# Redistribution of the start-up work of the first FFN group: x transposes, weight low parts and unit order across PE, ACT, DVE and GpSimd

A Trainium2 kernel in raw Bass, reviewed for correctness before it was run.

## The reference

~~~python
import math
import jax, jax.numpy as jnp
from jax import lax
import numpy as np
D_MODEL = 2048
BATCH = 1
SEQ = 256
DEPTH = 1
MIX_WIDTH = D_MODEL
GROUP_DIM = 128
CONV_WIDTH = MIX_WIDTH // 2
GM_WIDTH = MIX_WIDTH - CONV_WIDTH
CONV_GROUPS = CONV_WIDTH // GROUP_DIM
GM_HEADS = GM_WIDTH // GROUP_DIM
CONV_K = 3
CHUNK = 128
D_FF = 256 * math.ceil(8 * D_MODEL / 3 / 256)
N_MEM = 256
XA_HEADS = 4
XA_HEAD_DIM = D_MODEL // XA_HEADS
IN_COLS = 3 * CONV_WIDTH + 2 * GM_WIDTH
EPS = 1e-6
kernel_name = "hybrid_conv_gmlp_macaron_xattn"
def _rmsnorm(x, g):
    x32 = x.astype(jnp.float32)
    y = x32 * lax.rsqrt(jnp.mean(x32 * x32, axis=-1, keepdims=True) + EPS)
    return (y * g.astype(jnp.float32)).astype(x.dtype)
def _swiglu(x, w_in, w_out):
    gate, up = jnp.split(x @ w_in, 2, axis=-1)
    return (jax.nn.silu(gate) * up) @ w_out
def _causal_dwconv(z, conv_w, conv_b):
    s = z.shape[1]
    zp = jnp.pad(z, ((0, 0), (CONV_K - 1, 0), (0, 0)))
    y = conv_b + conv_w[CONV_K - 1] * z
    for k in range(CONV_K - 1):
        y = y + conv_w[k] * zp[:, k:k + s]
    return y
def _spatial_gating(u, v, g_v, w_s, b_s):
    b, s, _ = v.shape
    vh = v.reshape(b, s // CHUNK, CHUNK, GM_HEADS, GROUP_DIM)
    vh = _rmsnorm(vh, g_v.reshape(GM_HEADS, GROUP_DIM))
    mask = jnp.tril(jnp.ones((CHUNK, CHUNK), dtype=bool))
    w = jnp.where(mask[None], w_s, jnp.zeros_like(w_s)).astype(vh.dtype)
    sg = jnp.einsum('hts,bnshc->bnthc', w, vh) + b_s.T[None, None, :, :, None].astype(vh.dtype)
    return u * sg.reshape(b, s, GM_WIDTH)
def _cross_attention(n, mem_n, w_q, w_k, w_v, w_o):
    b, s, _ = n.shape
    m = mem_n.shape[1]
    q = (n @ w_q).reshape(b, s, XA_HEADS, XA_HEAD_DIM)
    k = (mem_n @ w_k).reshape(b, m, XA_HEADS, XA_HEAD_DIM)
    v = (mem_n @ w_v).reshape(b, m, XA_HEADS, XA_HEAD_DIM)
    scores = jnp.einsum('bshd,bmhd->bhsm', q, k).astype(jnp.float32) * (XA_HEAD_DIM ** -0.5)
    p = jax.nn.softmax(scores, axis=-1).astype(q.dtype)
    o = jnp.einsum('bhsm,bmhd->bshd', p, v).reshape(b, s, XA_HEADS * XA_HEAD_DIM)
    return o @ w_o
def setup_inputs(seed: int = 0) -> dict:
    key = jax.random.key(seed)
    ks = jax.random.split(key, 32)
    f32 = jnp.float32
    def w(k, shape, fan_in):
        return jax.random.normal(k, shape, f32) * (fan_in ** -0.5)
    def gain(k, shape):
        return 1.0 + 0.1 * jax.random.normal(k, shape, f32)
    L = DEPTH
    return {
        "x": jax.random.normal(ks[0], (BATCH, SEQ, D_MODEL), f32),
        "mem": jax.random.normal(ks[1], (BATCH, N_MEM, D_MODEL), f32),
        "g_ffn1": gain(ks[2], (L, D_MODEL)),
        "w_ffn1_in": w(ks[3], (L, D_MODEL, 2 * D_FF), D_MODEL),
        "w_ffn1_out": w(ks[4], (L, D_FF, D_MODEL), D_FF),
        "g_mix": gain(ks[5], (L, D_MODEL)),
        "w_mix_in": w(ks[6], (L, D_MODEL, IN_COLS), D_MODEL),
        "conv_w": w(ks[7], (L, CONV_K, CONV_WIDTH), CONV_K),
        "conv_b": 0.01 * jax.random.normal(ks[8], (L, CONV_WIDTH), f32),
        "g_gm_v": gain(ks[9], (L, GM_WIDTH)),
        "w_spatial": w(ks[10], (L, GM_HEADS, CHUNK, CHUNK), CHUNK),
        "b_spatial": 1.0 + 0.1 * jax.random.normal(ks[11], (L, GM_HEADS, CHUNK), f32),
        "w_mix_out": w(ks[12], (L, MIX_WIDTH, D_MODEL), MIX_WIDTH),
        "g_xattn": gain(ks[13], (L, D_MODEL)),
        "g_mem": gain(ks[14], (L, D_MODEL)),
        "w_xq": w(ks[15], (L, D_MODEL, D_MODEL), D_MODEL),
        "w_xk": w(ks[16], (L, D_MODEL, D_MODEL), D_MODEL),
        "w_xv": w(ks[17], (L, D_MODEL, D_MODEL), D_MODEL),
        "w_xo": w(ks[18], (L, D_MODEL, D_MODEL), D_MODEL),
        "g_ffn2": gain(ks[19], (L, D_MODEL)),
        "w_ffn2_in": w(ks[20], (L, D_MODEL, 2 * D_FF), D_MODEL),
        "w_ffn2_out": w(ks[21], (L, D_FF, D_MODEL), D_FF),
        "g_final": gain(ks[22], (D_MODEL,)),
    }
def reference(x, mem, g_ffn1, w_ffn1_in, w_ffn1_out, g_mix, w_mix_in, conv_w, conv_b,
              g_gm_v, w_spatial, b_spatial, w_mix_out, g_xattn, g_mem, w_xq, w_xk, w_xv,
              w_xo, g_ffn2, w_ffn2_in, w_ffn2_out, g_final):
    h = x
    splits = [CONV_WIDTH, 2 * CONV_WIDTH, 3 * CONV_WIDTH, 3 * CONV_WIDTH + GM_WIDTH]
    for l in range(DEPTH):
        h = h + 0.5 * _swiglu(_rmsnorm(h, g_ffn1[l]), w_ffn1_in[l], w_ffn1_out[l])
        z = _rmsnorm(h, g_mix[l]) @ w_mix_in[l]
        gate_b, gate_c, h_c, u, v = jnp.split(z, splits, axis=-1)
        y_conv = gate_b * _causal_dwconv(gate_c * h_c, conv_w[l], conv_b[l])
        y_gm = _spatial_gating(u, v, g_gm_v[l], w_spatial[l], b_spatial[l])
        h = h + jnp.concatenate([y_conv, y_gm], axis=-1) @ w_mix_out[l]
        h = h + _cross_attention(_rmsnorm(h, g_xattn[l]), _rmsnorm(mem, g_mem[l]),
                                 w_xq[l], w_xk[l], w_xv[l], w_xo[l])
        h = h + 0.5 * _swiglu(_rmsnorm(h, g_ffn2[l]), w_ffn2_in[l], w_ffn2_out[l])
    return _rmsnorm(h, g_final)
_drawn_inputs = setup_inputs
def setup_inputs(seed=0):
    import zlib
    import numpy as np
    out = dict(_drawn_inputs(seed))
    spreads = {}
    factors = {'conv_b': 8.0, 'g_xattn': 8.0, 'g_mem': 5.592, 'g_ffn2': 7.575}
    for name, (base, spread) in spreads.items():
        noise = np.random.default_rng([zlib.crc32(name.encode()), seed]).standard_normal(out[name].shape)
        drawn = base * np.exp(spread * noise) if base else spread * noise
        out[name] = __import__('jax').numpy.asarray(drawn.astype(out[name].dtype))
    for name, factor in factors.items():
        out[name] = (out[name] * factor).astype(out[name].dtype)
    return out
~~~

## The kernel before

This version passed the check below.

Parts that the change does not touch are left out, as marked.

~~~python
from contextlib import ExitStack
import concourse.bass as bass
from concourse import mybir
ALU = mybir.AluOpType
ACT = mybir.ActivationFunctionType
AX_X = mybir.AxisListType.X
F32 = mybir.dt.float32
F32R = mybir.dt.float32r
P = 128
TOK = 2
SEQ = TOK * P
Q = 32
BLK = 512
GW = 2 * BLK
SETW = 4 * BLK
RAW = 7
RING = 5
LATE = 13
EPS = 1e-6
XA_HEADS = 4
X_PARTS = ((0, 1), (1, 2), (2, 4), (4, 8), (8, 12), (12, 16))
def starts(steps):
    at, n = {}, 0
    for name, k in steps:
        at[name] = n
        n += k
    return at
def build(nc, x, mem, g_ffn1, w_ffn1_in, w_ffn1_out, g_mix, w_mix_in, conv_w, conv_b, g_gm_v, w_spatial, b_spatial,
          w_mix_out, g_xattn, g_mem, w_xq, w_xk, w_xv, w_xo, g_ffn2, w_ffn2_in, w_ffn2_out, g_final, out):
    D = x.shape[2]
    KD = D // P
    FF = w_ffn1_out.shape[1]
    KF = FF // P
    FG = FF // BLK
    HEADS = w_spatial.shape[1]
    HALF = GW // P
    HD = D // XA_HEADS
    DT = HD // P
    SCALE = float(HD) ** -0.5
    assert FG % 2 == 1 and D == 2 * GW and HEADS == HALF
    groups = [(f"ffn1_in{g}", KD) for g in range(FG)] + [("ffn1_out0", KF), ("ffn1_out1", KF)]
    groups += [(n, KD) for n in ("C", "H", "B", "V", "U", "mix_out0", "mix_out1", "q0", "q1", "k0", "k1", "v0", "v1",
                                 "xo0", "xo1")]
    groups += [(f"ffn2_in{g}", KD) for g in range(FG)] + [("ffn2_out0", KF), ("ffn2_out1", KF)]
    UNIT0 = starts(groups)
    UNITS = dict(groups)
    SET = {name: i % 2 for i, (name, _) in enumerate(groups)}
    def done(group):
        return UNIT0[group] + UNITS[group]
    pool_units = [*range(UNIT0["ffn1_in0"] + 7, UNIT0["ffn1_in0"] + 15, 2), *range(UNIT0["mix_out0"] + 5, done("mix_out0"), 2),
                  *range(UNIT0["mix_out1"] + 1, done("mix_out1"), 2), *range(UNIT0["q0"] + 5, UNIT0["q0"] + 13, 2),
                  *(UNIT0[name] + k for name in ("k1", "v0") for k in (5, 7, 8, 10, 12, 14))]
    LOW = {}
    for n in range(done("ffn2_out1")):
        LOW[n] = sum(m <= n for m in pool_units) if n in pool_units else n + 1 - sum(m < n for m in pool_units)
    f1 = [(f"ffn1_in{g}", 2) for g in range(FG)]
    f2 = [(f"ffn2_in{g}", 2) for g in range(FG)]
    TURN = starts([("x0", 4), ("x1", 4)] + f1 + [("ffn1_out0", 4), ("ffn1_out1", 4), ("H", 4), ("B", 4),
                  ("U", 4), ("mix_out0", 4), ("mix_out1", 4), ("q0", 4), ("q1", 4),
                  ("k0", 4), ("p0", 2), ("k1", 4), ("p1", 2), ("xo0", 4), ("xo1", 4)] + f2)
    HI = starts([("x0", 4), ("x1", 4)] + f1 + [("ffn1_out0", 4), ("ffn1_out1", 4), ("U", 4), ("mix_out0", 4),
                ("mix_out1", 4), ("q0", 4), ("q1", 4), ("k0", 4), ("p0", 2), ("k1", 4),
                ("p1", 2), ("pv0", 4), ("pv1", 4), ("xo0", 4), ("xo1", 4)] + f2)
    TAKEN = starts([("x0", 4), ("x1", 4)] + f1 + [("ffn1_out0", 4), ("ffn1_out1", 4), ("U", 4),
                   ("mix_out0", 4), ("mix_out1", 4), ("q0", 4), ("q1", 4), ("k0", 4),
                   ("p0", 2), ("k1", 4), ("p1", 2), ("pv0", 4), ("pv1", 4), ("xo0", 4), ("xo1", 4)] + f2)
    STAGED = starts([(f"ffn1_in{g}", 2) for g in range(FG)] + [(n, 2) for n in (
        "ffn1_out0", "ffn1_out1", "H", "B", "U", "mix_out0", "mix_out1", "q0", "q1", "k0", "k1", "xo0", "xo1")]
        + [(f"ffn2_in{g}", 2) for g in range(FG)] + [("ffn2_out0", 2), ("ffn2_out1", 2 * TOK + 1)])
    SQUARED = starts([(n, 2) for n in ("x0", "x1", "ffn1_out0", "ffn1_out1", "mix_out0", "mix_out1", "mem0", "mem1",
                                       "xo0", "xo1", "ffn2_out0")] + [("ffn2_out1", 2 * TOK + 1)])
    NORM = starts([(n, 1) for n in ("x", "ffn1", "v", "mix", "mem", "xo", "final0", "final1")])
    BASE = (nc.sbuf_base + 31) // 32 * 32
    KB = 1024
    PITCH = 256
    place = {"at": BASE}
    def lane(at, to):
# ... lines 78 to 87 left out
    LANE = place["at"] % PITCH
# ... lines 89 to 137 left out
    assert big + 2 * KF * KB <= nc.sbuf_usable_end
    vectors = [("g_ffn1", g_ffn1[0], KD), ("g_mix", g_mix[0], KD), ("g_xattn", g_xattn[0], KD), ("g_mem", g_mem[0], KD),
               ("g_ffn2", g_ffn2[0], KD), ("conv_w", conv_w[0].rearrange("k c -> (k c)"), 3 * HALF),
               ("conv_b", conv_b[0], HALF), ("b_spatial", b_spatial[0].rearrange("h t -> (h t)"), HEADS)]
    ROW = starts([(n, k) for n, _, k in vectors])
    NROWS = sum(k for _, _, k in vectors)
    def col(name, k):
        return cols[:, ROW[name] + k:ROW[name] + k + 1]
    with ExitStack() as ctx:
        def sem(name):
            return ctx.enter_context(nc.semaphore(name))
        ps = ctx.enter_context(nc.psum_tensor("ps", [P, 2 * SETW], F32))
# ... lines 150 to 156 left out
        staged = sem("staged")
        turned = sem("turned")
        hi_taken = sem("hi_taken")
        taken = sem("taken")
# ... lines 161 to 166 left out
        act_step = sem("act_step")
        x_loaded = [sem(f"x_loaded{i}") for i in range(len(X_PARTS))]
        half_loaded = sem("half_loaded")
        first_half = sem("first_half")
# ... lines 171 to 219 left out
        def _(sp):
# ... lines 221 to 240 left out
            def load_x(i):
                part = slice(X_PARTS[i][0] * P, X_PARTS[i][1] * P)
                sp.dma_start(h[:, :, part], xv[:, :, part]).then_inc(x_loaded[i], 16)
            load_x(0)
            sp.dma_start(raw[:, 0, 0:BLK], first(0)[:, 0, :]).then_inc(half_loaded, 16)
# ... lines 246 to 265 left out
            load_pair("q", w_xq, KD)
            load_pair("k", w_xk, KD)
            load_pair("v", w_xv, KD)
            load_pair("xo", w_xo, KD)
            sp.wait_ge(pv_done, 8)
            sp.dma_start(g_fin[:, :], g_final.partition_broadcast(P)).then_inc(gfin_loaded, 16)
            load_ffn_in(2, w_ffn2_in)
            load_pair("ffn2_out", w_ffn2_out, KF)
            ov = out[0].rearrange("(t p) n -> p t n", p=P)
            for c in range(2):
                sp.wait_ge(out_ready[c], 1)
                sp.dma_start(ov[:, 0, c * GW:(c + 1) * GW], h[:, 0, c * GW:(c + 1) * GW]).then_inc(out_stored, 16)
            for c in (0, 1, 3):
                sp.wait_ge(end_ready[c], 1)
                sp.dma_start(ov[:, 1, c * BLK:(c + 1) * BLK], h[:, 1, c * BLK:(c + 1) * BLK]).then_inc(out_stored, 16)
            sp.wait_ge(out_stored, 16 * 6)
        @block.gpsimd
        def _(pool):
            pool.memset(ident[:, :], 0.0).then_inc(ident_zero, 1)
            pool.wait_ge(ident_zero, 1)
            pool.affine_select(out=ident[:, :], in_=ident[:, :], compare_op=ALU.not_equal, fill=1.0, base=0,
                               pattern=[[-1, P]], channel_multiplier=1).then_inc(ident_ready, 1)
            def low_units(units):
                for u in units:
                    pool.wait_ge(hi_ready, u + 1)
                    nc.gpsimd.tensor_tensor(w_lo[:, u % RAW, :], raw[:, u % RAW, :], w_hi[:, u % RING, :].bitcast(F32),
                                            ALU.subtract).then_inc(lo_pool, 1)
            low_units(pool_units[:4])
            pool.wait_ge(ws_loaded, 16)
            pool.affine_select(out=ws[:, :, :], in_=ws[:, :, :], compare_op=ALU.is_ge, fill=0.0, base=0,
                               pattern=[[0, HEADS], [-1, P]], channel_multiplier=1).then_inc(ws_masked, 1)
            low_units(pool_units[4:])
            pool.wait_ge(staged, STAGED["ffn2_out1"] + 3)
            nc.gpsimd.tensor_tensor(stage[:, 1, 0:BLK], h[:, 1, GW:GW + BLK], g_fin[:, GW:GW + BLK],
                                    ALU.mult).then_inc(gained_pool, 1)
        @block.scalar
        def _(act):
            def hi_units(unit0, k0, k1):
                for k in range(k0, k1):
                    u = unit0 + k
                    act.wait_ge(raw_loaded[u % RAW], 16 * (u // RAW + 1))
                    if u >= RING:
                        act.wait_ge(unit_used, u - RING + 1)
                    nc.scalar.activation(w_hi[:, u % RING, :], raw[:, u % RAW, :], ACT.Copy).then_inc(hi_ready, 1)
            def hi_scaled(dst, k0, g, s, name, b0=0, b1=4):
                for b in range(b0, b1):
                    act.wait_ge(turned, TURN[name] + b + 1)
                    for j in range(2):
                        k = 2 * b + j
                        ins = nc.scalar.activation(dst[:, k0 + k, :], bank(s, k * SEQ, SEQ), ACT.Copy, scale=col(g, k0 + k))
                    ins.then_inc(hi_taken, 1)
            def hi_mem(c, k0, k1):
                act.wait_ge(mem_turned, c + 1)
                for k in range(c * HALF + k0, c * HALF + k1):
                    nc.scalar.activation(memT_hi[:, k, :], memT_nat[:, k, :], ACT.Copy,
                                         scale=col("g_mem", k)).then_inc(mem_hi, 1)
            def hi_plain(dst, k0, s, banks, ready, first, b0=0):
                for b in range(banks):
                    act.wait_ge(ready, first + b + 1)
# ... lines 325 to 354 left out
            def ffn_in(f, norm):
                u0 = UNIT0[f"ffn{f}_in0"]
                act.wait_ge(rstd_ready, NORM[norm] + 1)
                for i in range(FG // 2):
                    for j in range(2):
# ... lines 360 to 362 left out
                        hi_units(unit0, 4, 11)
                        hi_plain(hidT_hi, i * 8 + 4 * j, j, 2, turned, i * 4 + (TURN[f"ffn{f}_in0"] + 2 * j))
                        hi_units(unit0, 11, KD)
            def ffn_out(f):
                last = f"ffn{f}_in{FG - 1}"
                u0 = UNIT0[f"ffn{f}_out0"]
                hi_units(u0, 0, 4)
                silu(SET[last], u0)
                hi_units(u0, 4, 11)
                hi_plain(hidT_hi, 4 * (FG - 1), SET[last], 2, turned, TURN[last])
                hi_units(u0, 11, KF)
            def load_rows(name, v, k, landed):
                act.dma_start(rows[ROW[name]:ROW[name] + k, :], v.rearrange("(r c) -> r c", c=P)).then_inc(landed, 16)
            load_rows(*vectors[0], gain_loaded)
            act.wait_ge(ident_ready, 1)
            nc.scalar.activation(small[:, 3, 0:1], ident[:, 0:1], ACT.Copy)
            act.wait_ge(cols_ready, 1)
            act.wait_ge(tile_turned, 1)
            nc.scalar.activation(xT_hi[:, 0, :], bank(1, 0, SEQ), ACT.Copy, scale=col("g_ffn1", 0)).then_inc(tile_hi, 1)
            act.wait_ge(half_loaded, 16)
            nc.scalar.activation(w_hi[:, 0, 0:BLK], raw[:, 0, 0:BLK], ACT.Copy).then_inc(first_half, 1)
            act.wait_ge(raw_loaded[0], 16)
            nc.scalar.activation(w_hi[:, 0, BLK:GW], raw[:, 0, BLK:GW], ACT.Copy).then_inc(hi_ready, 1)
            act.wait_ge(turned, TURN["x0"] + 1)
            nc.scalar.activation(xT_hi[:, 1, :], bank(1, 7 * SEQ, SEQ), ACT.Copy, scale=col("g_ffn1", 1)).then_inc(hi_taken, 1)
            hi_units(0, 1, 3)
            hi_scaled(xT_hi, 0, "g_ffn1", 1, "x0", 1, 2)
            hi_units(0, 3, 4)
            hi_scaled(xT_hi, 0, "g_ffn1", 1, "x0", 2, 4)
            hi_units(0, 4, 6)
            hi_scaled(xT_hi, HALF, "g_ffn1", 1, "x1", 0, 2)
            hi_units(0, 6, 9)
            squares(h, 0, "x0")
            for k, (v0, v1) in ((9, (1, 3)), (10, (3, 5)), (11, (5, len(vectors)))):
                hi_units(0, k, k + 1)
                for v in vectors[v0:v1]:
                    load_rows(*v, rows_loaded)
            hi_scaled(xT_hi, HALF, "g_ffn1", 1, "x1", 2, 4)
            hi_units(0, 12, 13)
            squares(h, 1, "x1")
            root("x", TOK)
            hi_units(0, 13, KD)
            act.dma_start(ws[:, :, :], w_spatial[0].rearrange("h t s -> t h s")).then_inc(ws_loaded, 16)
            act.dma_start(g_v[:, :], g_gm_v[0].partition_broadcast(P)).then_inc(gv_loaded, 16)
            ffn_in(1, "x")
            ffn_out(1)
            u = UNIT0["ffn1_out1"]
            resid("ffn1_out0", 0, xT_hi, "g_mix", u, SET["ffn1_out0"], LATE)
            hi_units(u, LATE, KF)
            u = UNIT0["C"]
            resid_turned("ffn1_out1", 1, xT_hi, "g_mix", u, SET["ffn1_out1"])
            hi_units(u, 12, 14)
            root("ffn1", TOK)
            hi_units(u, 14, KD)
            u = UNIT0["H"]
            hi_units(u, 0, 4)
            act.wait_ge(unit_used, done("C"))
            act.wait_ge(rstd_ready, NORM["ffn1"] + 1)
            for t in range(TOK):
# ... lines 422 to 426 left out
            for b in range(4):
                act.wait_ge(turned, TURN["H"] + b + 1)
                nc.scalar.activation(zT[:, 2 * b:2 * b + 2, :].rearrange("p k t -> p (k t)"), bank(SET["H"], b * BLK, BLK),
                                     ACT.Copy)
# ... lines 431 to 440 left out
            hi_units(u, 0, 4)
            act.wait_ge(unit_used, done("V"))
            for t in range(TOK):
                nc.scalar.activation(v_buf[:, t, :], bank(SET["V"], t * GW, GW), ACT.Copy,
# ... lines 445 to 457 left out
            hi_units(u, 14, KD)
            u = UNIT0["mix_out0"]
            hi_units(u, 0, 10)
            hi_plain(yT_hi, HALF, SET["U"], 4, turned, TURN["U"])
            hi_units(u, 10, KD)
            u = UNIT0["mix_out1"]
            hi_units(u, 0, 6)
            act.wait_ge(staged, STAGED["mix_out0"] + TOK)
            squares(h, 0, "mix_out0")
            hi_units(u, 6, LATE + 1)
            hi_scaled(xT_hi, 0, "g_xattn", SET["mix_out0"], "mix_out0")
            hi_units(u, LATE + 1, KD)
            u = UNIT0["q0"]
# ... lines 471 to 487 left out
            hi_units(u, 8, 14)
            hi_plain(qT_hi, 0, SET["q0"], 4, turned, TURN["q0"])
            hi_units(u, 14, 15)
            root("mem", TOK)
# ... lines 492 to 497 left out
            hi_units(u, 4, 14)
            hi_plain(qT_hi, HALF, SET["q1"], 4, turned, TURN["q1"])
            hi_units(u, 14, KD)
            for pair, running in enumerate(("k1", "v0")):
                u = UNIT0[running]
                s = SET[f"k{pair}"]
                hi_units(u, 0, 11)
                hi_plain(kT_hi, pair * HALF, s, 4, turned, TURN[f"k{pair}"])
                hi_units(u, 11, 13)
                act.wait_ge(nbias_ready, pair + 1)
# ... lines 508 to 513 left out
                hi_units(u, 13, KD)
                hi_plain(pT_hi, 4 * pair, s, 2, turned, TURN[f"p{pair}"], b0=2)
            for pair, running in enumerate(("v1", "xo0")):
                u = UNIT0[running]
                s = SET[f"v{pair}"]
                hi_units(u, 0, 4)
                act.wait_ge(unit_used, done(f"v{pair}"))
                act.wait_ge(rstd_ready, NORM["mem"] + 1)
                for t in range(TOK):
# ... lines 523 to 541 left out
            hi_units(u, 4, KF)
            def end_square(n, t, c0, c1, part):
                act.wait_ge(staged, STAGED["ffn2_out1"] + n + 1)
                act.wait_ge(squared, SQUARED["ffn2_out1"] + n)
                nc.scalar.activation(scratch[:, 0:c1 - c0], h[:, t, c0:c1], ACT.Square,
                                     accum_out=ssq_end[:, t, part:part + 1]).then_inc(squared, 1)
            def end_root(t, n, part):
                act.wait_ge(ms_ready, NORM[f"final{t}"] + 1)
                act.wait_ge(squared, SQUARED["ffn2_out1"] + n + 1)
                nc.scalar.activation(small[:, 1, 0:1], ssq_end[:, t, part:part + 1], ACT.Sqrt, scale=1.0 / D,
                                     bias=ms_part[:, t:t + 1]).then_inc(root_ready, 1)
            nc.scalar.activation(small[:, 1, 0:1], ident[:, 0:1], ACT.Sqrt)
# ... lines 554 to 571 left out
        def _(dve):
# ... lines 573 to 577 left out
            def lo_units(unit0, k0, k1):
                for k in range(k0, k1):
# ... lines 580 to 583 left out
                    nc.vector.tensor_tensor(w_lo[:, u % RAW, :], raw[:, u % RAW, :], w_hi[:, u % RING, :].bitcast(F32),
                                            ALU.subtract).then_inc(lo_ready, 1)
            def lo_scaled(dst, hi, k0, g, s, name, b0=0, b1=4):
                for b in range(b0, b1):
                    dve.wait_ge(hi_taken, HI[name] + b + 1)
# ... lines 589 to 614 left out
            def add_resid(name, c, coef):
                dve.wait_ge(unit_used, done(name))
                for t in range(TOK):
                    hs = h[:, t, c * GW:(c + 1) * GW]
                    nc.vector.scalar_tensor_tensor(out=hs, in0=bank(SET[name], t * GW, GW), scalar=coef, in1=hs,
                                                   op0=ALU.mult, op1=ALU.add).then_inc(staged, 1)
            def resid(name, c, coef, g, first, by_dve=False):
# ... lines 622 to 625 left out
                else:
                    lo_units(first, 4, 8)
                lo_scaled(xT_lo, xT_hi, c * HALF, g, SET[name], name)
            def turn_blocks(src, s, tiles, n0, n1, tile0=0):
                dst = bank(s, tile0 * SEQ, tiles * SEQ).rearrange("p (k t b) -> p t k b", t=TOK, b=P)
                src = src.rearrange("p t (k c) -> p t k c", c=P)
                for n in range(n0, n1):
# ... lines 633 to 635 left out
                    if n == 15:
                        ins.then_inc(turned, tiles // 2)
            def turn_sbuf(dst, src, landed, n0, n1):
                dst = dst.rearrange("p k (t b) -> p t k b", t=TOK)
# ... lines 640 to 657 left out
            def resid_turned(name, c, coef, g, u):
# ... lines 659 to 662 left out
                dve.wait_ge(staged, STAGED[name] + TOK)
                turn_blocks(src[:, :, 0:BLK], SET[name], HALF // 2, 0, 4)
                lo_units(u, 4, 5)
                turn_blocks(src[:, :, 0:BLK], SET[name], HALF // 2, 4, 8)
                lo_units(u, 5, 6)
                turn_blocks(src[:, :, 0:BLK], SET[name], HALF // 2, 8, 16)
                lo_units(u, 6, 7)
                lo_scaled(xT_lo, xT_hi, c * HALF, g, SET[name], name, 0, 2)
                lo_units(u, 7, 8)
                for i in range(4):
                    turn_blocks(src[:, :, BLK:GW], SET[name], HALF // 2, 4 * i, 4 * i + 4, HALF // 2)
                    lo_units(u, 8 + i, 9 + i)
                lo_scaled(xT_lo, xT_hi, c * HALF, g, SET[name], name, 2, 4)
                lo_units(u, 12, 14)
            def turn_between(name, src, u):
                lo_units(u, 4, 5)
                dve.wait_ge(staged, STAGED[name] + TOK)
                for i in range(8):
                    turn_blocks(src, SET[name], HALF, 2 * i, 2 * i + 2)
                    lo_units(u, 5 + i, 6 + i)
            def gate(s, silus):
# ... lines 684 to 688 left out
            def ffn_in(f):
                u0 = UNIT0[f"ffn{f}_in0"]
                s0 = (f - 1) * 2 * FG
                for i in range(FG // 2):
                    for j in range(2):
# ... lines 694 to 698 left out
                        for q in range(4):
                            turn_blocks(stage[:, :, 0:BLK], j, BLK // P, 4 * q, 4 * q + 4)
                            lo_units(unit0, 5 + q, 6 + q)
                        lo_units(unit0, 9, 11)
                        lo_plain(hidT_lo, hidT_hi, i * 8 + 4 * j, j, 2, i * 4 + (HI[f"ffn{f}_in0"] + 2 * j))
                        lo_units(unit0, 11, KD)
            def ffn_out(f):
# ... lines 706 to 711 left out
                for q in range(4):
                    turn_blocks(stage[:, :, 0:BLK], SET[last], BLK // P, 4 * q, 4 * q + 4)
                    lo_units(u0, 5 + q, 6 + q)
                lo_units(u0, 9, 11)
                lo_plain(hidT_lo, hidT_hi, 4 * (FG - 1), SET[last], 2, HI[last])
                lo_units(u0, 11, KF)
            def scaled(name, scale):
                dve.wait_ge(unit_used, done(name))
                for t in range(TOK):
                    nc.vector.tensor_scalar(stage[:, t, :], bank(SET[name], t * GW, GW), scale[:, t:t + 1], None,
                                            ALU.mult).then_inc(staged, 1)
            halves = (ssq[:, 0, :], ssq[:, 1, :])
            dve.wait_ge(rows_turned, 1)
            nc.vector.tensor_copy(cols[:, 0:KD], bank(0, 0, KD)).then_inc(cols_ready, 1)
            dve.wait_ge(cols_ready, 1)
            dve.wait_ge(tile_hi, 1)
            nc.vector.scalar_tensor_tensor(out=xT_lo[:, 0, :], in0=bank(1, 0, SEQ), scalar=col("g_ffn1", 0),
                                           in1=xT_hi[:, 0, :].bitcast(F32), op0=ALU.mult,
                                           op1=ALU.subtract).then_inc(tile_lo, 1)
            dve.wait_ge(first_half, 1)
            lo_units(0, 0, 1)
            dve.wait_ge(hi_taken, HI["x0"] + 1)
            nc.vector.scalar_tensor_tensor(out=xT_lo[:, 1, :], in0=bank(1, 7 * SEQ, SEQ), scalar=col("g_ffn1", 1),
                                           in1=xT_hi[:, 1, :].bitcast(F32), op0=ALU.mult,
                                           op1=ALU.subtract).then_inc(taken, 1)
            lo_units(0, 1, 2)
            lo_scaled(xT_lo, xT_hi, 0, "g_ffn1", 1, "x0", 1, 2)
            lo_units(0, 2, 4)
            lo_scaled(xT_lo, xT_hi, 0, "g_ffn1", 1, "x0", 2, 4)
            lo_units(0, 4, 6)
            lo_scaled(xT_lo, xT_hi, HALF, "g_ffn1", 1, "x1", 0, 2)
            lo_units(0, 6, 7)
            dve.wait_ge(x_loaded[5], 16)
            dve.wait_ge(turned, TURN["x1"] + 2)
            for q in range(4):
                turn_blocks(h[:, :, 12 * P:D], 1, 4, 4 * q, 4 * q + 4, 4)
                lo_units(0, 7 + q, 8 + q)
            lo_units(0, 11, 12)
            lo_scaled(xT_lo, xT_hi, HALF, "g_ffn1", 1, "x1", 2, 4)
            lo_units(0, 12, 13)
            dve.wait_ge(squared, SQUARED["x1"] + 2)
            norm("x", halves, D, rstd[:, :])
            lo_units(0, 13, 14)
            lo_units(0, 14, KD)
            dve.wait_ge(rows_turned, 2)
            nc.vector.tensor_copy(cols[:, KD:NROWS], bank(1, KD, NROWS - KD)).then_inc(cols_ready, 1)
            dve.wait_ge(cols_ready, 2)
            ffn_in(1)
            ffn_out(1)
            u = UNIT0["ffn1_out1"]
            resid("ffn1_out0", 0, 0.5, "g_mix", u, by_dve=True)
            lo_units(u, LATE, KF)
            u = UNIT0["C"]
            resid_turned("ffn1_out1", 1, 0.5, "g_mix", u)
            dve.wait_ge(squared, SQUARED["ffn1_out1"] + 2)
            norm("ffn1", halves, D, rstd[:, :])
            lo_units(u, 14, KD)
            u = UNIT0["H"]
            lo_units(u, 0, 4)
            dve.wait_ge(ws_masked, 1)
            for n in range(16):
                q, j = n // 4, n % 4
                ins = nc.vector.transpose(wsT[j * Q:(j + 1) * Q, :, q * Q:(q + 1) * Q],
                                          ws[q * Q:(q + 1) * Q, :, j * Q:(j + 1) * Q])
                if n % 4 == 3:
# ... lines 777 to 780 left out
            lo_units(u, 0, 4)
            dve.wait_ge(unit_used, done("H"))
            for t in range(TOK):
                dve.wait_ge(c_taken, t + 1)
# ... lines 785 to 800 left out
            cv = convT[:, :, :].rearrange("p k t -> p (k t)")
            dve.wait_ge(turned, TURN["B"] + 4)
            nc.vector.tensor_tensor(cv, cv, bank(SET["B"], 0, SETW), ALU.mult).then_inc(yc_product, 1)
            lo_units(u, LATE, LATE + 2)
# ... lines 805 to 823 left out
            turn_sbuf(memT_nat[:, 0:HALF, :], mem_nat[:, :, 0:GW], mem_turned, 14, 16)
            u = UNIT0["mix_out0"]
            lo_units(u, 0, 4)
            dve.wait_ge(unit_used, done("U"))
            dve.wait_ge(sg_ready, HEADS)
            for t in range(TOK):
# ... lines 830 to 833 left out
            for i in range(4):
                turn_blocks(stage[:, :, :], SET["U"], HALF, 4 * i, 4 * i + 4)
                lo_units(u, 5 + i, 6 + i)
            lo_plain(yT_lo, yT_hi, HALF, SET["U"], 2, HI["U"])
# ... lines 838 to 842 left out
            lo_units(u, 0, 3)
            add_resid("mix_out0", 0, 1.0)
            lo_units(u, 3, 4)
            dve.wait_ge(staged, STAGED["mix_out0"] + TOK)
            for i in range(8):
                turn_blocks(h[:, :, 0:GW], SET["mix_out0"], HALF, 2 * i, 2 * i + 2)
                lo_units(u, 4 + i, 5 + i)
                if i % 2 == 0:
                    turn_sbuf(memT_nat[:, HALF:KD, :], mem_nat[:, :, GW:D], mem_turned, 8 + i, 10 + i)
            lo_units(u, 12, 13)
            lo_units(u, LATE, LATE + 1)
            lo_scaled(xT_lo, xT_hi, 0, "g_xattn", SET["mix_out0"], "mix_out0", 0, 2)
            lo_units(u, LATE + 1, LATE + 2)
            lo_scaled(xT_lo, xT_hi, 0, "g_xattn", SET["mix_out0"], "mix_out0", 2, 4)
            lo_units(u, LATE + 2, KD)
            u = UNIT0["q0"]
# ... lines 859 to 862 left out
            for i in range(4):
                turn_blocks(h[:, :, GW:D], SET["mix_out1"], HALF, 4 * i, 4 * i + 4)
                lo_units(u, 4 + i, 5 + i)
            lo_scaled(xT_lo, xT_hi, HALF, "g_xattn", SET["mix_out1"], "mix_out1", 0, 2)
            lo_units(u, 8, 11)
            lo_scaled(xT_lo, xT_hi, HALF, "g_xattn", SET["mix_out1"], "mix_out1", 2, 4)
            lo_units(u, 11, 13)
            dve.wait_ge(squared, SQUARED["mix_out1"] + 2)
            norm("mix", halves, D, rstd[:, :])
            lo_units(u, 13, KD)
            for c, running in enumerate(("q1", "k0")):
# ... lines 874 to 879 left out
                for i in range(8):
                    if i == (4, 0)[c]:
                        lo_mem(c, 0, 4)
                    if i == (6, 1)[c]:
                        lo_mem(c, 4, HALF)
                    turn_blocks(stage[:, :, :], SET[name], HALF, 2 * i, 2 * i + 2)
                    lo_units(u, 5 + i, 6 + i)
                lo_units(u, 13, 14)
# ... lines 888 to 894 left out
            for pair, running in enumerate(("k1", "v0")):
# ... lines 896 to 901 left out
                for i in range(4):
                    turn_blocks(stage[:, :, :], SET[name], HALF, 4 * i, 4 * i + 4)
                    lo_units(u, 4 + i, 5 + i)
                lo_plain(kT_lo, kT_hi, pair * HALF, SET[name], 2, HI[name])
# ... lines 906 to 920 left out
                for n in range(16):
# ... lines 922 to 924 left out
                    if n == 15:
                        ins.then_inc(turned, 2)
                    elif j == 3:
                        lo_units(u, 13 + q, 14 + q)
# ... lines 929 to 971 left out
            minus, rt, inv, r = (small[:, i, 0:1] for i in range(4))
            def end_part(t, n, part, last):
                dve.wait_ge(squared, SQUARED["ffn2_out1"] + n + 1)
                ins = nc.vector.scalar_tensor_tensor(out=ms_part[:, t:t + 1], in0=ssq_end[:, t, part:part + 1],
# ... lines 976 to 980 left out
                else:
                    chain(ins)
            def end_rstd(t, n, part):
                dve.wait_ge(squared, SQUARED["ffn2_out1"] + n + 1)
                chain(nc.vector.scalar_tensor_tensor(out=minus, in0=ssq_end[:, t, part:part + 1], scalar=-0.5 / D,
                                                     in1=minus, op0=ALU.mult, op1=ALU.add))
                dve.wait_ge(root_ready, NORM[f"final{t}"] + 1)
# ... lines 988 to 1014 left out
        def _(pe):
            def mul_units(unit0, n, k0, k1, T_hi, T_lo, s, only=None):
                for k in range(k0, k1):
                    pe.wait_ge(hi_ready, unit0 + (k + 1))
                    for xs, ws_ in ((T_hi, w_hi), (T_lo, w_hi), (T_hi, w_lo)):
                        if ws_ is w_lo:
                            u = unit0 + k
                            pe.wait_ge(lo_pool if u in pool_units else lo_ready, LOW[u])
                        for t in range(TOK) if only is None else only[:1]:
                            for b in range(2) if only is None else only[1:]:
# ... lines 1025 to 1031 left out
                    elif k == n - 1:
                        ins.then_inc(last_block, 1)
            def turn(src, s, k1, k0=0):
                for k in range(k0, k1):
                    for t in range(TOK):
                        ins = nc.tensor.transpose(bank(s, k * SEQ + t * P, P), src(k, t), ident[:, :])
                    if k % 2 == 1:
                        ins.then_inc(turned, 1)
            def from_half(a, c):
                return lambda k, t: a[:, t, c * GW + k * P:c * GW + (k + 1) * P]
            def group(name, T_hi, T_lo, k0, k1, only=None):
# ... lines 1043 to 1090 left out
            def first_pass(k, xs, ws_, blocks):
# ... lines 1092 to 1096 left out
                return ins
            assert SET["ffn1_in0"] == 0
            pe.wait_ge(ident_ready, 1)
            warm(6)
# ... lines 1101 to 1103 left out
            def turn_first(k, at):
                pe.wait_ge(x_loaded[k], 16)
                for t in range(TOK):
                    ins = nc.tensor.transpose(bank(1, at + t * P, P), h[:, t, k * P:(k + 1) * P], ident[:, :])
                return ins
            turn_first(0, 0).then_inc(tile_turned, 1)
            warm(8)
            pe.wait_ge(first_half, 1)
            pe.wait_ge(tile_hi, 1)
            first_pass(0, xT_hi, w_hi, (0,))
            pe.wait_ge(tile_lo, 1)
            first_pass(0, xT_lo, w_hi, (0,))
            pe.wait_ge(hi_ready, 1)
            first_pass(0, xT_hi, w_hi, (1,))
            first_pass(0, xT_lo, w_hi, (1,))
            turn_first(1, 7 * SEQ).then_inc(turned, 1)
            pe.wait_ge(lo_ready, 1)
            first_pass(0, xT_hi, w_lo, (0, 1)).then_inc(unit_used, 1)
            pe.wait_ge(hi_taken, HI["x0"] + 1)
            pe.wait_ge(hi_ready, 2)
            first_pass(1, xT_hi, w_hi, (0, 1))
            pe.wait_ge(x_loaded[2], 16)
            turn(from_half(h, 0), 1, X_PARTS[2][1], X_PARTS[2][0])
            pe.wait_ge(taken, TAKEN["x0"] + 1)
            first_pass(1, xT_lo, w_hi, (0, 1))
            pe.wait_ge(lo_ready, 2)
            first_pass(1, xT_hi, w_lo, (0, 1)).then_inc(unit_used, 1)
            pe.wait_ge(taken, TAKEN["x0"] + 2)
            group("ffn1_in0", xT_hi, xT_lo, 2, 3)
            pe.wait_ge(x_loaded[3], 16)
            turn(from_half(h, 0), 1, X_PARTS[3][1], X_PARTS[3][0])
            group("ffn1_in0", xT_hi, xT_lo, 3, 4)
            pe.wait_ge(taken, TAKEN["x0"] + 3)
            group("ffn1_in0", xT_hi, xT_lo, 4, 5)
            pe.wait_ge(x_loaded[4], 16)
            pe.wait_ge(taken, TAKEN["x0"] + 4)
            turn(from_half(h, 1), 1, 4, 0)
            group("ffn1_in0", xT_hi, xT_lo, 5, 8)
            pe.wait_ge(taken, TAKEN["x1"] + 2)
            group("ffn1_in0", xT_hi, xT_lo, 8, 12)
            pe.wait_ge(taken, TAKEN["x1"] + 4)
            group("ffn1_in0", xT_hi, xT_lo, 12, 14)
            pe.wait_ge(rows_loaded, 16 * (len(vectors) - 1))
            nc.tensor.transpose(bank(1, 0, NROWS), rows[0:NROWS, :], ident[0:NROWS, 0:NROWS]).then_inc(rows_turned, 1)
            group("ffn1_in0", xT_hi, xT_lo, 14, KD)
            pe.wait_ge(cols_ready, 2)
            ffn_in(1)
            ffn_out(1)
            pe.wait_ge(taken, TAKEN["ffn1_out0"] + 4)
            group("C", xT_hi, xT_lo, 0, 8)
            pe.wait_ge(taken, TAKEN["ffn1_out1"] + 2)
            group("C", xT_hi, xT_lo, 8, 12)
            pe.wait_ge(taken, TAKEN["ffn1_out1"] + 4)
            group("C", xT_hi, xT_lo, 12, KD)
            group("H", xT_hi, xT_lo, 0, KD)
            pe.wait_ge(c_taken, TOK)
            group("B", xT_hi, xT_lo, 0, KD)
            pe.wait_ge(z_taken, HALF)
            group("V", xT_hi, xT_lo, 0, KD)
            pe.wait_ge(yc_product, 1)
            group("U", xT_hi, xT_lo, 0, 10)
            pe.wait_ge(ws_turned, 1)
            pe.wait_ge(vn_ready, TOK)
            for hd in range(HEADS):
                ins = nc.tensor.matmul(bank(SET["V"], hd * SEQ, SEQ), wsT[:, hd, :], v_buf[:, :, hd * P:(hd + 1) * P],
# ... lines 1169 to 1173 left out
            pe.wait_ge(yc_ready, 1)
            group("mix_out0", yT_hi, yT_lo, 0, 4)
            group("mix_out0", yT_hi, yT_lo, 4, 8)
            pe.wait_ge(taken, TAKEN["U"] + 2)
            group("mix_out0", yT_hi, yT_lo, 8, 12)
            pe.wait_ge(taken, TAKEN["U"] + 4)
            group("mix_out0", yT_hi, yT_lo, 12, KD)
            pe.wait_ge(taken, TAKEN["U"] + 4)
            group("mix_out1", yT_hi, yT_lo, 0, KD)
            pe.wait_ge(taken, TAKEN["mix_out0"] + 4)
            group("q0", xT_hi, xT_lo, 0, 8)
            pe.wait_ge(taken, TAKEN["mix_out1"] + 2)
# ... lines 1186 to 1238 left out
_INS = ["x", "mem", "g_ffn1", "w_ffn1_in", "w_ffn1_out", "g_mix", "w_mix_in", "conv_w", "conv_b", "g_gm_v", "w_spatial",
        "b_spatial", "w_mix_out", "g_xattn", "g_mem", "w_xq", "w_xk", "w_xv", "w_xo", "g_ffn2", "w_ffn2_in",
        "w_ffn2_out", "g_final"]
def kernel(**inputs):
# ... lines 1243 to 1247 left out
    for name in _INS:
        a = np.ascontiguousarray(inputs[name])
        arrays[f"in_{name}"] = a
        args.append(nc.dram_tensor(f"in_{name}", a.shape, mybir.dt.from_np(a.dtype), kind="ExternalInput").ap())
    shape = arrays["in_x"].shape
    args.append(nc.dram_tensor("out_0", shape, F32, kind="ExternalOutput").ap())
# ... lines 1254 to 1257 left out
~~~

## The change

The change takes start-up load off TensorE while the first FFN group runs. The transposes of x tiles 8 to 11 move from PE to 32×32 block transposes on the Vector engine, interleaved with weight low-part units as was already done for tiles 12 to 15. To make room, units 3 and 5 join the units whose low parts GpSimd computes. ScalarE casts units 4 to 7 before it takes the new x tiles, and PE's first group is split to match the order in which operands arrive.

~~~diff
--- before.py
+++ after.py
@@ -46,9 +46,9 @@
     UNITS = dict(groups)
     SET = {name: i % 2 for i, (name, _) in enumerate(groups)}
     def done(group):
         return UNIT0[group] + UNITS[group]
-    pool_units = [*range(UNIT0["ffn1_in0"] + 7, UNIT0["ffn1_in0"] + 15, 2), *range(UNIT0["mix_out0"] + 5, done("mix_out0"), 2),
+    pool_units = [*range(UNIT0["ffn1_in0"] + 3, UNIT0["ffn1_in0"] + 15, 2), *range(UNIT0["mix_out0"] + 5, done("mix_out0"), 2),
                   *range(UNIT0["mix_out1"] + 1, done("mix_out1"), 2), *range(UNIT0["q0"] + 5, UNIT0["q0"] + 13, 2),
                   *(UNIT0[name] + k for name in ("k1", "v0") for k in (5, 7, 8, 10, 12, 14))]
     LOW = {}
     for n in range(done("ffn2_out1")):
@@ -289,13 +289,13 @@
                 for u in units:
                     pool.wait_ge(hi_ready, u + 1)
                     nc.gpsimd.tensor_tensor(w_lo[:, u % RAW, :], raw[:, u % RAW, :], w_hi[:, u % RING, :].bitcast(F32),
                                             ALU.subtract).then_inc(lo_pool, 1)
-            low_units(pool_units[:4])
+            low_units(pool_units[:6])
             pool.wait_ge(ws_loaded, 16)
             pool.affine_select(out=ws[:, :, :], in_=ws[:, :, :], compare_op=ALU.is_ge, fill=0.0, base=0,
                                pattern=[[0, HEADS], [-1, P]], channel_multiplier=1).then_inc(ws_masked, 1)
-            low_units(pool_units[4:])
+            low_units(pool_units[6:])
             pool.wait_ge(staged, STAGED["ffn2_out1"] + 3)
             nc.gpsimd.tensor_tensor(stage[:, 1, 0:BLK], h[:, 1, GW:GW + BLK], g_fin[:, GW:GW + BLK],
                                     ALU.mult).then_inc(gained_pool, 1)
         @block.scalar
@@ -388,11 +388,11 @@
             hi_units(0, 1, 3)
             hi_scaled(xT_hi, 0, "g_ffn1", 1, "x0", 1, 2)
             hi_units(0, 3, 4)
             hi_scaled(xT_hi, 0, "g_ffn1", 1, "x0", 2, 4)
-            hi_units(0, 4, 6)
+            hi_units(0, 4, 8)
             hi_scaled(xT_hi, HALF, "g_ffn1", 1, "x1", 0, 2)
-            hi_units(0, 6, 9)
+            hi_units(0, 8, 9)
             squares(h, 0, "x0")
             for k, (v0, v1) in ((9, (1, 3)), (10, (3, 5)), (11, (5, len(vectors)))):
                 hi_units(0, k, k + 1)
                 for v in vectors[v0:v1]:
@@ -737,17 +737,16 @@
             lo_units(0, 1, 2)
             lo_scaled(xT_lo, xT_hi, 0, "g_ffn1", 1, "x0", 1, 2)
             lo_units(0, 2, 4)
             lo_scaled(xT_lo, xT_hi, 0, "g_ffn1", 1, "x0", 2, 4)
-            lo_units(0, 4, 6)
-            lo_scaled(xT_lo, xT_hi, HALF, "g_ffn1", 1, "x1", 0, 2)
-            lo_units(0, 6, 7)
-            dve.wait_ge(x_loaded[5], 16)
-            dve.wait_ge(turned, TURN["x1"] + 2)
-            for q in range(4):
-                turn_blocks(h[:, :, 12 * P:D], 1, 4, 4 * q, 4 * q + 4, 4)
-                lo_units(0, 7 + q, 8 + q)
-            lo_units(0, 11, 12)
+            for part, u in ((4, 4), (5, 9)):
+                dve.wait_ge(x_loaded[part], 16)
+                for q in range(4):
+                    turn_blocks(h[:, :, X_PARTS[part][0] * P:X_PARTS[part][1] * P], 1, 4, 4 * q, 4 * q + 4, 4 * (part - 4))
+                    lo_units(0, u + q, u + q + 1)
+                if part == 4:
+                    lo_scaled(xT_lo, xT_hi, HALF, "g_ffn1", 1, "x1", 0, 2)
+                    lo_units(0, 8, 9)
             lo_scaled(xT_lo, xT_hi, HALF, "g_ffn1", 1, "x1", 2, 4)
             lo_units(0, 12, 13)
             dve.wait_ge(squared, SQUARED["x1"] + 2)
             norm("x", halves, D, rstd[:, :])
@@ -1133,13 +1132,11 @@
             pe.wait_ge(x_loaded[3], 16)
             turn(from_half(h, 0), 1, X_PARTS[3][1], X_PARTS[3][0])
             group("ffn1_in0", xT_hi, xT_lo, 3, 4)
             pe.wait_ge(taken, TAKEN["x0"] + 3)
-            group("ffn1_in0", xT_hi, xT_lo, 4, 5)
-            pe.wait_ge(x_loaded[4], 16)
+            group("ffn1_in0", xT_hi, xT_lo, 4, 6)
             pe.wait_ge(taken, TAKEN["x0"] + 4)
-            turn(from_half(h, 1), 1, 4, 0)
-            group("ffn1_in0", xT_hi, xT_lo, 5, 8)
+            group("ffn1_in0", xT_hi, xT_lo, 6, 8)
             pe.wait_ge(taken, TAKEN["x1"] + 2)
             group("ffn1_in0", xT_hi, xT_lo, 8, 12)
             pe.wait_ge(taken, TAKEN["x1"] + 4)
             group("ffn1_in0", xT_hi, xT_lo, 12, 14)
~~~

## The check

The check is the build for the chip, then a run in the instruction-level simulator with its race detector on. The run must end, and the outputs must be finite and agree with the reference within bounds. The ways it can end:

A. it passes
B. a data race: two accesses to the same memory (SBUF, PSUM or DRAM) that nothing orders, a PSUM bank conflict among them
C. a semaphore race: a wait that different increments can meet, or an increment or clear that is not ordered with a wait and can change what the wait sees
D. deadlock or hang: instructions wait on each other for ever, whether the build finds the cycle, the simulator stops, or the run times out
E. NaN or inf turns up in an output or on the way
F. wrong values: finite, but they differ from the reference by more than the check allows
G. a read of memory that was never written or still holds another tile's data, or an access out of bounds
H. the build refuses the kernel: no space, an operand or instruction that the hardware rules do not allow, or a check of the builder such as low-precision accumulation
I. the chip stops the program with an error

## The review, before the run

**`turned`, now raised by PE and then DVE.** PE raises it four times for x0. DVE adds 2 after part 4 and 2 after part 5 (`tiles // 2`), giving 6 and 8, and ACT waits for x1 at 5 to 8. DVE cannot increment early. Before its loop it runs `lo_scaled(... "x0", 2, 4)`, which waits for `hi_taken` at HI["x0"]+4. ACT gives that only after seeing `turned` at 4. Safe.

**PSUM set 1.**
- Part 4 overwrites offsets 0 to 4·SEQ, which held tiles 0, 2 and 3.
- ACT's reads there precede `hi_taken` 4. DVE's own reads are ordered through `taken` x0+2, PE's part-3 transposes, `turned` and `hi_taken`.
- Part 5 overwrites tiles 4 to 7 after `lo_scaled(... "x1", 0, 2)` has waited on ACT, which waited on DVE's part-4 increment.
- PE's matmuls are in set 0 meanwhile. Its rows transpose into set 1 still waits for `taken` x1+4. Safe.

**Loads of h.** DVE waits for `x_loaded[part]` before each block transpose. `squares(h, 1, "x1")` follows `turned` x1+4, which covers both parts. Safe.

**xT operands.** PE units 4 and 5 need k = 4 and 5, covered by `taken` x0+3. Units 6 and 7 wait for x0+4. Safe.

**GpSimd.** Pool units in the group are now 3, 5, 7, 9, 11 and 13, and `pool_units[:6]` matches. The w_lo slot is safe because `hi_ready` for u implies `unit_used` ≥ u−4, and RAW is 7.

**Deadlock.** ACT's casts of units 4 to 7 need at most `unit_used` 3. DVE's wait for unit 12 follows its increment to `turned` x1+4, so ACT can reach that cast. No cycle is visible. The sp load order is hidden, but x part 4 would have to queue behind the raw load of unit 11 to block.

**`lo_ready` counts: the least trusted place.** DVE's calls over this group, trip by trip:
- `lo_units` covers 0, 1 and 2 to 3.
- Part 4 (u=4) covers 4, 5, 6, 7, then `lo_units(0, 8, 9)`.
- Part 5 (u=9) covers 9, 10, 11, **12**.
- After `lo_scaled(... "x1", 2, 4)`, the retained line `lo_units(0, 12, 13)` covers **12 again**.
- Then 13 to 15.

The old loop started at 7 and ended at 10, with 11 and 12 issued separately. The new one already reaches 12. Unit 12 is even, so it is not a pool unit and is not skipped. The visible body ends in an unconditional subtract with `.then_inc(lo_ready, 1)`.

DVE therefore issues 0, 1, 2, 4, 6, 8, 10, 12, 12, 14, 15. LOW[12] = 13−5 = 8 and LOW[14] = 15−6 = 9.

- PE's unit 12 waits for `lo_ready` 8, met by the first subtract, and for `taken` x1+4, raised just before the second. Its read of w_lo[5] (12 % 7) is unordered with DVE's second write of that slot.
- The repeat also reads w_hi[2] and raw[5]. ACT's overwrite of w_hi[2] for unit 17 waits for `unit_used` 13, which does not cover the repeat, and in `ffn_in` for `rstd_ready`, which does.
- PE's unit 14 waits for 9, which the repeat meets. DVE's real unit 14 comes only after `norm("x", ...)`. PE can read w_lo[0] while it still holds unit 7's low part or is being written.
- Every later DVE unit is released one increment early.

The engines run in parallel and only semaphores order them (the Trainium skill, "Trainium Architecture — The Big Picture"), so nothing else closes this. `lo_ready` has DVE as its sole, in-order incrementer, which makes this a memory race rather than a semaphore race. Extra increments cannot starve a `wait_ge`, so it is not a hang. The stale low parts would be finite, and the race detector should stop the run first.

**Numerics.** The transposes are value-exact, and the repeated subtract stores the same data if its inputs are intact.

Chances: A 3%, B 85%, C 4%, D 2%, E 1%, F 4%, G 0.5%, H 0.3%, I 0.2%.
Forecast: B

## The result

The version failed with a data race.

~~~text
RaceCondition: Single-core race (core 0)
READ(raw_52) without proper synchronization with prior op WRITE(w_lo_53) which is DVE instruction #53, but this READ is only synchronized with DVE instructions through #52.
Prior Instruction I-4610 : DVE TensorTensor wait:S[hi_ready]>=13 out=[dt.float32r@w_lo_53_set+5120:[[7168, 128], [1, 1024]]] in=[dt.float32@raw_52_set+5120:[[7168, 128], [1, 1024]], dt.float32@w_hi_54_set+2048:[[5120, 128], [1, 1024]]] op=AluOpType.subtract  update:S[lo_ready]++1
Current Instruction I-4618 : DVE TensorTensor wait:S[hi_ready]>=13 out=[dt.float32r@w_lo_53_set+5120:[[7168, 128], [1, 1024]]] in=[dt.float32@raw_52_set+5120:[[7168, 128], [1, 1024]], dt.float32@w_hi_54_set+2048:[[5120, 128], [1, 1024]]] op=AluOpType.subtract  update:S[lo_ready]++1
Prior Instruction Traceback:
  File
~~~

## The repair

A later version passed the same check. Against the failing version:

~~~diff
--- before.py
+++ after.py
@@ -741,19 +741,18 @@
             for part, u in ((4, 4), (5, 9)):
                 dve.wait_ge(x_loaded[part], 16)
                 for q in range(4):
                     turn_blocks(h[:, :, X_PARTS[part][0] * P:X_PARTS[part][1] * P], 1, 4, 4 * q, 4 * q + 4, 4 * (part - 4))
                     lo_units(0, u + q, u + q + 1)
                 if part == 4:
                     lo_scaled(xT_lo, xT_hi, HALF, "g_ffn1", 1, "x1", 0, 2)
                     lo_units(0, 8, 9)
             lo_scaled(xT_lo, xT_hi, HALF, "g_ffn1", 1, "x1", 2, 4)
-            lo_units(0, 12, 13)
             dve.wait_ge(squared, SQUARED["x1"] + 2)
             norm("x", halves, D, rstd[:, :])
             lo_units(0, 13, 14)
             lo_units(0, 14, KD)
             dve.wait_ge(rows_turned, 2)
             nc.vector.tensor_copy(cols[:, KD:NROWS], bank(1, KD, NROWS - KD)).then_inc(cols_ready, 1)
             dve.wait_ge(cols_ready, 2)
             ffn_in(1)
             ffn_out(1)
~~~

## Why

The fault is one unit issued twice on the Vector engine. The new loop `for part, u in ((4, 4), (5, 9)):` calls `lo_units(0, u + q, u + q + 1)` for q = 0 to 3. With part 5 these calls cover units 9, 10, 11 and 12. The old code had ended its loop at unit 10 and made separate calls for 11 and 12. The change removed `lo_units(0, 11, 12)` but kept `lo_units(0, 12, 13)`. Unit 12 is not in `pool_units`, so DVE subtracts it both times.

Both instructions in the message are that unit. Each waits for `hi_ready` 13, which is u + 1 for u = 12. Each uses offset 5120, which is slot 12 % 7 = 5 of 1024 elements, and `w_hi` offset 2048, which is slot 12 % 5 = 2. Each raises `lo_ready`.

The "#53" and "#52" can be counted. This assumes one instruction per n in `turn_blocks`, two per b in `lo_scaled` and none in the omitted lines at the head of DVE's block; parts of all three are left out.
- The copy of `cols`, the two xT_lo tiles and units 0 and 1 make 5.
- x0 block 1, unit 2 and x0 blocks 2 to 3 bring it to 12.
- Part 4's sixteen transposes and units 4 and 6 bring it to 30.
- x1 blocks 0 to 1 and unit 8 bring it to 35.
- Part 5's sixteen transposes and unit 10 bring it to 52.
- The first unit 12 is #53.

The last transpose, #52, raises `turned`. ACT waits for that and raises `hi_taken`, on which `lo_scaled(... "x1", 2, 4)` waits. DVE is thereby ordered after #52. No wait before the second unit 12 covers #53's own increment of `lo_ready`.

The tool sets a read of `raw_52` against a write of `w_lo_53`. That implies that `w_lo` lies on the same bytes as `raw`, which the equal offsets and row pitch fit. The layout lines are left out, so this is inferred. If so, the subtract works in place, and the repeat would compute the low part minus the high part.

The extra increment does further damage on paper. PE waits for LOW[12] = 8, which the first subtract meets, so PE's read is not ordered with the repeat's write. LOW[14] = 9 is met by the repeat instead of by unit 14's own subtract. The run stopped before reporting either.

The repair deletes `lo_units(0, 12, 13)` and nothing else. Unit 12 is then the eighth DVE subtract and unit 14 the ninth, as LOW requires. The second read and write no longer exist, so this cures the fault and does not merely quiet the check. The repaired version passes with the rest of the change kept: the wider `pool_units`, `low_units(pool_units[:6])`, ACT's `hi_units(0, 4, 8)`, PE's regrouping and DVE's transposes of part 4. None of those caused the failure.

The evidence does not settle which later access would have been reported next, nor what values a run past this point would give.

## On a chip

It would very likely do harm: PE's `lo_ready` wait for unit 12 is met by the first subtract although the second has yet to rewrite the slot, and that wait for every later DVE unit is met one increment early, so PE can multiply with wrong weight parts. This rests on the code's semaphore counts, and for the in-place damage on the overlap that the message implies. The skill's page "VectorE: DVE Perf Modes" says that program order alone does not make a same-engine read-after-write safe, but also that one intervening DVE instruction removed the stale read, so the reported pair might well run in order. If the subtract works in place, that order is what leaves the low part minus the high part in the slot.

## The review in hindsight

The forecast was right, and listing DVE's calls trip by trip decided it: "Part 5 (u=9) covers 9, 10, 11, **12**", followed by the retained call.

It differs from the report in which pair collides. The review named PE's read against DVE's second write. The tool stopped at the two DVE subtracts themselves. That pair was open to the same tracing, since no wait on `lo_ready` stands between them.

The line "the repeated subtract stores the same data if its inputs are intact" took `raw` and `w_lo` for separate memory. The message implies that they overlap, so the first subtract would destroy the input of the second. Likewise the slot for unit 14 would more likely hold its raw weights than "unit 7's low part". The layout is left out above, so the review could only have suspected this, from both tensors being indexed `u % RAW`.

## What to carry to other kernels

When a change moves calls over unit ranges into a loop or shifts its start, write out every unit each engine issues and check that each appears exactly once. A unit issued twice also adds one to its counting semaphore, so every later wait on that count is met one increment early, and `wait_ge` hides the surplus. Do not assume that a repeated instruction is harmless: it may work in place, and order on one engine does not replace a semaphore for a read after a write.
